# Rewrite of the bilinear kernel: block-diagonal bf16 matmuls over casting weight loads, scheduled by hand with semaphores in one critical section

A Trainium2 kernel in Tile, reviewed for correctness before it was run.

## The reference

~~~python
import numpy as np
def setup_inputs():
    batch, dim_i, dim_j, dim_k = 32, 256, 256, 128
    return {
        "x": np.random.randn(batch, dim_i).astype(np.float32),
        "y": np.random.randn(batch, dim_j).astype(np.float32),
        "weight": np.random.randn(dim_k, dim_i, dim_j).astype(np.float32),
    }
def reference(x: np.ndarray, y: np.ndarray, weight: np.ndarray) -> np.ndarray:
    return np.einsum('bi,bj,kij->bk', x, y, weight).astype(np.float32)
import numpy as _np_drawn
_drawn = setup_inputs
def setup_inputs():
    _np_drawn.random.seed(89404950)
    return _drawn()
~~~

## The kernel before

This version passed the check below.

~~~python
from contextlib import ExitStack
import concourse.bass as bass
import concourse.tile as tile
from concourse import bass_utils, mybir
from concourse._compat import with_exitstack
from concourse.masks import make_identity
@with_exitstack
def kernel_body(
    ctx: ExitStack,
    tc: tile.TileContext,
    x: bass.AP,
    y: bass.AP,
    weight: bass.AP,
    out: bass.AP,
):
    nc = tc.nc
    P = 128
    f32 = mybir.dt.float32
    mult = mybir.AluOpType.mult
    add = mybir.AluOpType.add
    B, I = x.shape
    _, J = y.shape
    K, _, _ = weight.shape
    T = P // B
    IC = I // P
    G = K // T
    assert T * B == P and IC * P == I and G * T == K
    consts = ctx.enter_context(tc.tile_pool(name="consts", bufs=1))
    wpool = ctx.enter_context(tc.tile_pool(name="wpool", bufs=16))
    psx = ctx.enter_context(tc.tile_pool(name="psx", bufs=1, space=bass.MemoryType.PSUM))
    pso = ctx.enter_context(tc.tile_pool(name="pso", bufs=6, space=bass.MemoryType.PSUM))
    tmps = ctx.enter_context(tc.tile_pool(name="tmps", bufs=2))
    w_v = weight.rearrange("(t g) (p ic) j -> g p t (ic j)", t=T, ic=IC)
    x_sb = consts.tile([B, I], f32)
    nc.scalar.dma_start(out=x_sb, in_=x)
    y4 = consts.tile([P, J], f32)
    for t in range(T):
        nc.scalar.dma_start(out=y4[t * B:(t + 1) * B, :], in_=y)
    ident = consts.tile([B, B], f32)
    make_identity(nc, ident)
    xt_ps = psx.tile([P, IC, B], f32)
    for ic in range(IC):
        nc.tensor.transpose(out=xt_ps[:, ic, :], in_=x_sb[:, ic::IC], identity=ident)
    xT = consts.tile([P, IC, B], f32)
    nc.vector.tensor_copy(out=xT, in_=xt_ps)
    acc = consts.tile([P, G], f32)
    for g in range(G):
        wt = wpool.tile([P, T, IC, J], f32)
        pieces = [(0, T)] if g < G - 1 else [(0, 2), (2, 3), (3, 4)]
        for lo, hi in pieces:
            nc.sync.dma_start(
                out=wt[:, lo:hi, :, :].rearrange("p t ic j -> p t (ic j)"),
                in_=w_v[g][:, lo:hi, :],
            )
        ps = pso.tile([P, J], f32)
        for ic in range(IC):
            for t in range(T):
                nc.tensor.matmul(
                    out=ps[t * B:(t + 1) * B, :],
                    lhsT=xT[:, ic, :],
                    rhs=wt[:, t, ic, :],
                    start=(ic == 0), stop=(ic == IC - 1),
                )
        tmp = tmps.tile([P, J], f32)
        nc.vector.tensor_tensor_reduce(
            out=tmp, in0=ps, in1=y4, scale=1.0, scalar=0.0,
            op0=mult, op1=add, accum_out=acc[:, g:g + 1],
        )
    for t in range(T):
        eng = nc.sync if t % 2 == 0 else nc.scalar
        eng.dma_start(out=out[:, t * G:(t + 1) * G], in_=acc[t * B:(t + 1) * B, :])
_INS = ['x', 'y', 'weight']
_OUTS = [((32, 128), 'float32')]
def kernel(**inputs):
    import numpy as _np
    import concourse.bacc as _bacc
    import concourse.tile as _tile
    from concourse import mybir as _mybir
    from concourse.bass_utils import run_bass_kernel_spmd as _run
    nc = _bacc.Bacc("TRN2", target_bir_lowering=False, num_devices=1)
    arrays, args = {}, []
    for name in _INS:
        a = _np.ascontiguousarray(inputs[name])
        if a.dtype.kind in "iu":
            a = a.astype(_np.int64)
        arrays[f"in_{name}_dram"] = a
        args.append(nc.dram_tensor(f"in_{name}_dram", a.shape, _mybir.dt.from_np(a.dtype), kind="ExternalInput").ap())
    for i, (shape, dtype) in enumerate(_OUTS):
        dt = _mybir.dt.from_np(_np.dtype(dtype))
        args.append(nc.dram_tensor(f"out_{i}_dram", shape, dt, kind="ExternalOutput").ap())
    with _tile.TileContext(nc) as tc:
        kernel_body(tc, *args)
    r = _run(nc, [arrays], core_ids=[0])
    got = tuple(r.results[0][f"out_{i}_dram"] for i in range(len(_OUTS)))
    return got[0]
~~~

## The change

The kernel computes out[b,k] from x, y and weight with one full 128-row contraction per (ip, kk) block. x is spread into a block-diagonal bf16 stationary operand, so a single matmul serves four values of kk and up to two values of g. Weights are cast to bf16 as they load, except block 0, which arrives in fp32 and is cast on the Scalar engine. Work is grouped into shrinking units whose ic order alternates, so that stationary weights carry over from one unit to the next. The Vector engine multiplies by y and reduces each bank while the PE fills others.

~~~diff
--- before.py
+++ after.py
@@ -2,9 +2,11 @@
 import concourse.bass as bass
 import concourse.tile as tile
 from concourse import bass_utils, mybir
 from concourse._compat import with_exitstack
-from concourse.masks import make_identity
+UNITS = (8, 8, 6, 4, 3, 2, 1)
+LAST = ((0, 4), (4, 6), (6, 7), (7, 8))
+BANKS = 8
 @with_exitstack
 def kernel_body(
     ctx: ExitStack,
     tc: tile.TileContext,
@@ -15,61 +17,193 @@
 ):
     nc = tc.nc
     P = 128
     f32 = mybir.dt.float32
+    bf16 = mybir.dt.bfloat16
     mult = mybir.AluOpType.mult
     add = mybir.AluOpType.add
     B, I = x.shape
     _, J = y.shape
     K, _, _ = weight.shape
-    T = P // B
-    IC = I // P
-    G = K // T
-    assert T * B == P and IC * P == I and G * T == K
-    consts = ctx.enter_context(tc.tile_pool(name="consts", bufs=1))
-    wpool = ctx.enter_context(tc.tile_pool(name="wpool", bufs=16))
-    psx = ctx.enter_context(tc.tile_pool(name="psx", bufs=1, space=bass.MemoryType.PSUM))
-    pso = ctx.enter_context(tc.tile_pool(name="pso", bufs=6, space=bass.MemoryType.PSUM))
-    tmps = ctx.enter_context(tc.tile_pool(name="tmps", bufs=2))
-    w_v = weight.rearrange("(t g) (p ic) j -> g p t (ic j)", t=T, ic=IC)
-    x_sb = consts.tile([B, I], f32)
-    nc.scalar.dma_start(out=x_sb, in_=x)
-    y4 = consts.tile([P, J], f32)
-    for t in range(T):
-        nc.scalar.dma_start(out=y4[t * B:(t + 1) * B, :], in_=y)
-    ident = consts.tile([B, B], f32)
-    make_identity(nc, ident)
-    xt_ps = psx.tile([P, IC, B], f32)
-    for ic in range(IC):
-        nc.tensor.transpose(out=xt_ps[:, ic, :], in_=x_sb[:, ic::IC], identity=ident)
-    xT = consts.tile([P, IC, B], f32)
-    nc.vector.tensor_copy(out=xT, in_=xt_ps)
-    acc = consts.tile([P, G], f32)
-    for g in range(G):
-        wt = wpool.tile([P, T, IC, J], f32)
-        pieces = [(0, T)] if g < G - 1 else [(0, 2), (2, 3), (3, 4)]
-        for lo, hi in pieces:
-            nc.sync.dma_start(
-                out=wt[:, lo:hi, :, :].rearrange("p t ic j -> p t (ic j)"),
-                in_=w_v[g][:, lo:hi, :],
+    KK = P // B
+    IP = P // KK
+    IC = I // IP
+    G = K // KK
+    Q = P // 32
+    assert KK * B == P and IP * KK == P and IC * IP == I and G * KK == K
+    assert sum(UNITS) == G and B == 32
+    sb = ctx.enter_context(tc.tile_pool(name="sb", bufs=1))
+    pp = ctx.enter_context(tc.tile_pool(name="pp", bufs=1, space=bass.MemoryType.PSUM))
+    w_v = weight.rearrange("(kk g) (ip ic) j -> g ip kk (ic j)", kk=KK, ic=IC)
+    w_sb = sb.tile([P, G, IC * J], bf16, name="w_sb")
+    w0 = sb.tile([P, IC * J], f32, name="w0")
+    x_sb = sb.tile([B, I], f32, name="x_sb")
+    y_sb = sb.tile([B, J], f32, name="y_sb")
+    ident = sb.tile([P, P], f32, name="ident")
+    mask = sb.tile([P, KK], f32, name="mask")
+    spread = sb.tile([B, B, KK], f32, name="spread")
+    x_rep = sb.tile([B, IC, IP, KK], f32, name="x_rep")
+    xt = sb.tile([P, IC, B], f32, name="xt")
+    xblk = sb.tile([P, IC, B, KK], bf16, name="xblk")
+    y4 = sb.tile([P, J], f32, name="y4")
+    tmp = sb.tile([P, J], f32, name="tmp")
+    acc = sb.tile([P, G], f32, name="acc")
+    ps = pp.tile([P, BANKS, 2, J], f32, name="ps")
+    units, g = [], 0
+    for n in UNITS:
+        units.append([(h, min(2, g + n - h)) for h in range(g, g + n, 2)])
+        g += n
+    prods = [p for u in units for p in u]
+    sem_of = {}
+    for g0, n in prods[:-1]:
+        s = tc.alloc_semaphore(f"w{g0}")
+        for g in range(g0, g0 + n):
+            sem_of[g] = s
+    s_last = [tc.alloc_semaphore(f"wl{lo}") for lo, _ in LAST]
+    s_w0 = tc.alloc_semaphore("w0f")
+    s_x = tc.alloc_semaphore("x")
+    s_y = tc.alloc_semaphore("y")
+    s_out = tc.alloc_semaphore("out")
+    s_pool = tc.alloc_semaphore("pool")
+    s_act = tc.alloc_semaphore("act")
+    s_pe = tc.alloc_semaphore("pe")
+    s_dve = tc.alloc_semaphore("dve")
+    with tc.tile_critical():
+        def quarter(eng, q):
+            p0, p1 = q * P // 4, (q + 1) * P // 4
+            eng.dma_start(
+                out=w0[p0:p1, :], in_=w_v[0][p0 // KK:p1 // KK],
+            ).then_inc(s_w0, 16)
+        quarter(nc.sync, 0)
+        quarter(nc.scalar, 1)
+        quarter(nc.sync, 2)
+        quarter(nc.scalar, 3)
+        nc.scalar.dma_start(out=x_sb, in_=x).then_inc(s_x, 16)
+        nc.sync.dma_start(out=y_sb, in_=y).then_inc(s_y, 16)
+        def load(g):
+            if g < G - 1:
+                nc.gpsimd.dma_start(out=w_sb[:, g, :], in_=w_v[g]).then_inc(sem_of[g], 16)
+                return
+            for s, (lo, hi) in zip(s_last, LAST):
+                nc.gpsimd.dma_start(
+                    out=w_sb[:, g, lo * J:hi * J], in_=w_v[g][:, :, lo * J:hi * J],
+                ).then_inc(s, 16)
+        load(1)
+        load(2)
+        nc.gpsimd.memset(ident, 0.0).then_inc(s_pool, 1)
+        nc.gpsimd.affine_select(
+            out=ident, in_=ident, compare_op=mybir.AluOpType.not_equal, fill=1.0,
+            base=0, pattern=[[-1, P]], channel_multiplier=1,
+        )._wait_ge(s_pool, 1).then_inc(s_pool, 1)
+        for g in range(3, G):
+            load(g)
+        for h in range(2):
+            lo, hi = h * IC * J // 2, (h + 1) * IC * J // 2
+            c = nc.scalar.copy(out=w_sb[:, 0, lo:hi], in_=w0[:, lo:hi])
+            if h == 0:
+                c._wait_ge(s_w0, 64)
+            c.then_inc(s_act, 1)
+        v = nc.vector
+        n_dve = 0
+        def done(ins):
+            nonlocal n_dve
+            n_dve += 1
+            ins.then_inc(s_dve, 1)
+            return n_dve
+        x_cols = x_sb.rearrange("b (ip ic) -> b ic ip", ic=IC)
+        for ic in range(IC):
+            c = v.tensor_copy(
+                out=x_rep[:, ic, :, :],
+                in_=x_cols[:, ic, :].unsqueeze(2).to_broadcast([B, IP, KK]),
             )
-        ps = pso.tile([P, J], f32)
-        for ic in range(IC):
-            for t in range(T):
-                nc.tensor.matmul(
-                    out=ps[t * B:(t + 1) * B, :],
-                    lhsT=xT[:, ic, :],
-                    rhs=wt[:, t, ic, :],
-                    start=(ic == 0), stop=(ic == IC - 1),
-                )
-        tmp = tmps.tile([P, J], f32)
-        nc.vector.tensor_tensor_reduce(
-            out=tmp, in0=ps, in1=y4, scale=1.0, scalar=0.0,
-            op0=mult, op1=add, accum_out=acc[:, g:g + 1],
+            if ic == 0:
+                c._wait_ge(s_x, 16)
+            t_rep = done(c)
+        v.wait_ge(s_dve, t_rep)
+        for q in range(Q):
+            c = v.transpose(
+                out=xt[q * 32:(q + 1) * 32, :, :],
+                in_=x_rep[:, :, q * IP // Q:(q + 1) * IP // Q, :],
+            )
+            done(c)
+        c = v.tensor_copy(
+            out=spread, in_=ident[:B, :B].unsqueeze(2).to_broadcast([B, B, KK]),
         )
-    for t in range(T):
-        eng = nc.sync if t % 2 == 0 else nc.scalar
-        eng.dma_start(out=out[:, t * G:(t + 1) * G], in_=acc[t * B:(t + 1) * B, :])
+        c._wait_ge(s_pool, 2)
+        t_spread = done(c)
+        c = v.tensor_reduce(
+            out=mask, in_=ident.rearrange("p (ip kk) -> p kk ip", kk=KK),
+            axis=mybir.AxisListType.X, op=add,
+        )
+        v.wait_ge(s_dve, done(c))
+        for kk in range(KK):
+            c = v.tensor_scalar(
+                out=xblk[:, :, :, kk], in0=xt, scalar1=mask[:, kk:kk + 1],
+                scalar2=None, op0=mult,
+            )
+            t_x = done(c)
+        pe = nc.tensor
+        n_pe = 0
+        pe.wait_ge(s_y, 16)
+        pe.matmul(
+            out=ps[:, BANKS - 1, 0, :], lhsT=spread.rearrange("p b kk -> p (b kk)"),
+            rhs=y_sb, start=True, stop=True,
+        )._wait_ge(s_dve, t_spread).then_inc(s_pe, 1)
+        n_pe += 1
+        t_y = done(v.tensor_copy(out=y4, in_=ps[:, BANKS - 1, 0, :])._wait_ge(s_pe, n_pe))
+        v.wait_ge(s_dve, t_y)
+        def product(out, lhsT, rhs, ic, first, last, load):
+            return pe.add_instruction(mybir.InstMatmult(
+                name=nc.get_next_instruction_name(), engine=mybir.EngineType.PE,
+                ins=[pe.lower_ap(rhs), pe.lower_ap(lhsT)], outs=[pe.lower_ap(out)],
+                start_tensor_calc=first, stop_tensor_calc=last,
+                tile_size=(P, P), tile_position=(0, 0), ldweights=load,
+            ))
+        freed = {b: 0 for b in range(BANKS)}
+        freed[BANKS - 1] = t_y
+        bank, held = 0, None
+        seen = {s_dve.name: 0}
+        pe.wait_ge(s_dve, t_x)
+        at_dve = t_x
+        for u, unit in enumerate(units):
+            banks = [(bank + i) % BANKS for i in range(len(unit))]
+            bank += len(unit)
+            up = (len(units) - 1 - u) % 2 == 0
+            order = range(IC) if up else range(IC - 1, -1, -1)
+            for n_ic, ic in enumerate(order):
+                for b, (g, n) in zip(banks, unit):
+                    if n_ic == 0 and freed[b] > at_dve:
+                        pe.wait_ge(s_dve, freed[b])
+                        at_dve = freed[b]
+                    if n_ic == 0 and g == 0:
+                        pe.wait_ge(s_act, 2)
+                    c = product(
+                        ps[:, b, :n, :], xblk[:, ic, :, :].rearrange("p b kk -> p (b kk)"),
+                        w_sb[:, g:g + n, ic * J:(ic + 1) * J], ic,
+                        first=(n_ic == 0), last=(n_ic == IC - 1), load=(held != ic),
+                    )
+                    held = ic
+                    if g + n == G:
+                        for s, (lo, _) in zip(s_last, LAST):
+                            if lo == ic:
+                                c._wait_ge(s, 16)
+                    elif n_ic == 0:
+                        c._wait_ge(sem_of[g], 16 * (n - (g == 0)))
+                    if n_ic == IC - 1:
+                        c.then_inc(s_pe, 1)
+            for b, (g, n) in zip(banks, unit):
+                n_pe += 1
+                for h in range(n):
+                    c = v.tensor_tensor_reduce(
+                        out=tmp, in0=ps[:, b, h, :], in1=y4, scale=1.0, scalar=0.0,
+                        op0=mult, op1=add, accum_out=acc[:, g + h:g + h + 1],
+                    )
+                    if h == 0:
+                        c._wait_ge(s_pe, n_pe)
+                    freed[b] = done(c)
+        out_v = out.rearrange("b (kk g) -> b kk g", kk=KK)
+        nc.sync.dma_start(out=out_v, in_=acc)._wait_ge(s_dve, n_dve).then_inc(s_out, 16)
+        nc.sync.wait_ge(s_out, 16)
 _INS = ['x', 'y', 'weight']
 _OUTS = [((32, 128), 'float32')]
 def kernel(**inputs):
     import numpy as _np
~~~

## The check

The check is the build for the chip, then a run in the instruction-level simulator with its race detector on. The run must end, and the outputs must be finite and agree with the reference within bounds. The ways it can end:

A. it passes
B. a data race: two accesses to the same memory (SBUF, PSUM or DRAM) that nothing orders, a PSUM bank conflict among them
C. a semaphore race: a wait that different increments can meet, or an increment or clear that is not ordered with a wait and can change what the wait sees
D. deadlock or hang: instructions wait on each other for ever, whether the build finds the cycle, the simulator stops, or the run times out
E. NaN or inf turns up in an output or on the way
F. wrong values: finite, but they differ from the reference by more than the check allows
G. a read of memory that was never written or still holds another tile's data, or an access out of bounds
H. the build refuses the kernel: no space, an operand or instruction that the hardware rules do not allow, or a check of the builder such as low-precision accumulation
I. the chip stops the program with an error

## The review, before the run

Sizes: KK=4, IP=32, IC=8, G=32. `UNITS` sums to 32 and gives 17 products, the last being (31, 1).

**Hand-built matmul (least trust).** `product` builds `InstMatmult` directly with `ldweights=(held != ic)`. The order alternates: unit 0 runs 0..7, unit 1 runs 7..0, and unit 6 runs upward. Each unit therefore starts on the ic already held. The fp32 y matmul comes before `held = None` is first used, so the first product loads. Field names and operand order cannot be confirmed from the text. The `ldweights` logic itself is consistent.

**Weight loads and waits.**
- Each pair's semaphore gets two DMAs, and the wait is `16 * (n - (g == 0))`, or 32. Pair 0 has one DMA and waits 16, and product (28,1) also waits 16. Every wait needs the full total, so no partial count can satisfy it.
- `s_w0` gets four quarters, and ACT waits 64.
- Both ACT copies increment `s_act`, and PE waits 2 before g=0.
- The last block has four pieces, each with its own semaphore, met at ic 0, 4, 6 and 7. Unit 6 runs upward, so each wait precedes its data.

**PSUM.** `ps` is 16 KiB per partition, exactly eight banks. A product writes 2×256 fp32, which is one bank, and each bank holds a single accumulation group.
- Banks by unit are 0–3, 4–7, 0–2, 3–4, 5–6, 7, 0.
- The y broadcast uses bank 7. Unit 1 waits for `t_y`=19, since `at_dve`=18.
- Unit 2 waits 21, 23, 25. Unit 3 waits 27, 29. Unit 4 waits 31, 33. Unit 5 waits 35. Unit 6 waits 37. Each value is the last reduction of that bank's previous use.
- `s_pe` rises on the final ic in product order, 2, 3, 4, 5 and so on, matching `n_pe`. PE and DVE never share a bank without an order.

**DVE chain.**
- x_rep copies are 1–8, then a wait on 8.
- Transposes are 9–12, spread is 13, mask is 14, then a wait on 14.
- xblk is 15–18. The y4 copy is 19, then a wait.
- Reductions are 20–51, and the output DMA waits 51.
- Every same-engine read after write has a semaphore. The Trainium skill's VectorE page says this is required.
- `tmp` is overwritten 32 times with no wait. It is never read and one in-order engine writes it, so only a detector that flags same-engine write-after-write would object.

**Deadlock.** The y matmul needs only DVE 13, and xblk needs nothing from PE. Later PE waits refer to reductions at least one unit back. No cycle.

**Layouts.**
- The transpose puts (ip, kk) on partitions: block ic of `x_rep` holds 8 ip × 4 kk = 32 columns, so `xt[q*32 + ip*4 + kk, ic, b]` is right.
- `mask[p,kk]` is 1 where p%4 == kk.
- Output row b*4+kk matches `out_v` "b kk g", and `y4` from `spread` uses the same rows.

**Shapes.** The DMAs pair a [128, 2048] SBUF side with a [32, 4, 2048] DRAM side, and the output DMA does likewise. The transpose pairs [32,8,8,4] with [32,8,32]. Element order agrees, and no SBUF pattern steps partitions in a later dim. A builder that insisted on equal shapes would refuse these.

**Casting.** The fp32→bf16 loads are on GpSimd. The Trainium skill's DMA page ties casting to that queue. The fp32 quarters go on SP and ACT without a cast.

**Space and initialisation.** SBUF use is about 149 KiB per partition. Every tile that is read is fully written first, and all 32 columns of `acc` are written. `ident` has its memset and select ordered by `s_pool`.

**Numerics.** Only x and weight are rounded to bf16, and sums stay fp32. The expected error is roughly 0.6 against an output spread of 256, about 0.2 %. Only a tight elementwise bound near zero would reject that.

No count or layout came out wrong. The remaining risk lies in what the builder accepts and in the unknown tolerance.

A 66%, B 8%, C 3%, D 2%, E 1%, F 6%, G 2%, H 11%, I 1%.

Forecast: A.

## The result

The version failed with a data race.

~~~text
RaceCondition: Single-core race (core 0)
WRITE(tmp_72) without proper synchronization with prior op WRITE(tmp_72) which is DVE instruction #20, but this WRITE is only synchronized with DVE instructions through #19.
Prior Instruction I-181 : DVE TENSOR_TENSOR_REDUCE wait:S[pe]>=2 out=[dt.float32@tmp_72_set:[[256, 128], [1, 256]], dt.float32@acc_73_set:[[32, 128], [1, 1]]] in=[dt.float32@ps_74_set:[[4096, 128], [1, 256]], dt.float32@y4_71_set:[[256, 128], [1, 256]], 0, 1] isa_opcode=174 verify=True op_name=TENSOR_TENSOR_REDUCE rd1_en=True subdim=0 shape=CustomDveShape.TTSS imm2=0.0 row=1 perf_max=0 stateful=False 
Current Instruction I-182 : DVE TENSOR_TENSOR_REDUCE out=[dt.float32@tmp_72_set:[[256, 128], [1, 256]], dt.float32@acc_73_set+1:[[32, 128], [1, 1]]] in=[dt.float32@ps_74_set+256:[[4096, 128], [1, 256]], dt.float32@y4_71_set:[[256, 128], [1, 256]], 0, 1] isa_opcode=174 verify=True op_name=TENSOR_TENSOR_REDUCE rd1_en=True subdim=0 shape=CustomDveShape.TTSS imm2=0.0 row=1 perf_max=0 stateful=False 
~~~

## The repair

A later version passed the same check. Against the failing version:

~~~diff
--- before.py
+++ after.py
@@ -45,7 +45,7 @@
     xt = sb.tile([P, IC, B], f32, name="xt")
     xblk = sb.tile([P, IC, B, KK], bf16, name="xblk")
     y4 = sb.tile([P, J], f32, name="y4")
-    tmp = sb.tile([P, J], f32, name="tmp")
+    tmp = sb.tile([P, G, J], bf16, name="tmp")
     acc = sb.tile([P, G], f32, name="acc")
     ps = pp.tile([P, BANKS, 2, J], f32, name="ps")
     units, g = [], 0
@@ -194,7 +194,7 @@
                 n_pe += 1
                 for h in range(n):
                     c = v.tensor_tensor_reduce(
-                        out=tmp, in0=ps[:, b, h, :], in1=y4, scale=1.0, scalar=0.0,
+                        out=tmp[:, g + h, :], in0=ps[:, b, h, :], in1=y4, scale=1.0, scalar=0.0,
                         op0=mult, op1=add, accum_out=acc[:, g + h:g + h + 1],
                     )
                     if h == 0:
~~~

## Which parts matter

Each of these was run through the same check:

- only the part of the repair at lines 48 to 48 (from `tmp = sb.tile([P, J], f32, name="tmp")`) of the failing version: was refused by the build ("AssertionError: custom_op TENSOR_TENSOR_REDUCE: free size mismatch: AP[0] has 256 elements per partition, AP[1] has 8192 elements per partition /   line 226, in kernel: kernel_body(tc, *args) /   line 196, in kernel_body: c = v.tensor_tensor_reduce(")
- only the part of the repair at lines 197 to 197 (from `out=tmp, in0=ps[:, b, h, :], in1=y4, scale=1.0, scalar=0.0,`) of the failing version: was refused by the build ("IndexError: too many indices for AP: access pattern is 2-dimensional, but 3 were indexed /   line 226, in kernel: kernel_body(tc, *args) /   line 197, in kernel_body: out=tmp[:, g + h, :], in0=ps[:, b, h, :], in1=y4, scale=1.0, scalar=0.0,")

## Why

**The fault.** All reductions write the same scratch tile. It is declared once, `tmp = sb.tile([P, J], f32, name="tmp")`, and every trip of the reduction loop issues `out=tmp, in0=ps[:, b, h, :], in1=y4, ...`. No wait before one of these writes covers the write just before it.

The whole schedule sits inside `with tc.tile_critical():` and orders itself with hand-written semaphores. The kernel before allocated a fresh `tmp` per trip from a Tile pool with `bufs=2`, where Tile placed the semaphores.

**The arithmetic.** Each DVE instruction passes through `done`, which adds one to `s_dve`:

- eight `x_rep` copies are 1 to 8;
- four transposes are 9 to 12;
- `spread` is 13 and `mask` is 14;
- four `xblk` writes are 15 to 18;
- the `y4` copy is 19.

The last wait of the Vector engine on its own semaphore is `v.wait_ge(s_dve, t_y)`, with `t_y` = 19. The first reduction (g = 0, h = 0) is 20. It carries `_wait_ge(s_pe, 2)`, because the y matmul made `n_pe` 1 and the first product makes it 2. This is the prior instruction in the message: `wait:S[pe]>=2`, writing column 0 of `acc` and reading the start of `ps`.

The second reduction is h = 1 of the same product. It writes `acc_73_set+1` and reads `ps_74_set+256`. Only h = 0 gets a wait, so this one has none. Its known order on the Vector engine still ends at 19, while 20 wrote the same 256 columns of `tmp`. Hence "DVE instruction #20, but this WRITE is only synchronized with DVE instructions through #19".

Later h = 0 reductions wait on `s_pe`. The most that can pass on is the older Vector values PE has waited for, not the reduction directly in front. The pair reported is the first of many of this kind. The message shows none of the later ones.

**The repair.** The tile becomes `[P, G, J]`, and the output becomes `tmp[:, g + h, :]`. Over the loop g + h takes each value 0 to 31 once, so no two reductions share a byte of `tmp`. The `acc` columns were already distinct.

This does not order the reductions. It removes the memory they shared, and so the conflict itself.

Both lines are needed. With the declaration alone, the build refuses the kernel, because the output then has 8192 elements per partition against 256. With the index alone, the build refuses it, because three indices meet a 2-dimensional tile.

**What is not needed or not settled.** The change of `tmp` to bf16 does not separate the writes. It halves the larger tile from 32 KiB to 16 KiB per partition. The other tiles take about 147 KiB, so an fp32 version should fit as well (not run).

A wait on `s_dve` for the preceding reduction, placed before each reduction, should also satisfy the detector (not run).

The semaphore counts, PSUM banks, casting loads and hand-built matmuls are the same in the version that passed, so none of them had to change to clear this failure.

## On a chip

Probably no harm: nothing in the code reads `tmp`, and the results go to separate columns of `acc`, so which write to `tmp` lands last does not matter. This rests on the code; no chip run is shown.

## The review in hindsight

The review found the exact place and then dismissed it: "`tmp` is overwritten 32 times with no wait. It is never read and one in-order engine writes it, so only a detector that flags same-engine write-after-write would object." The check runs a race detector, so that condition was the question to settle. It was left as an aside, with B at 8%.

The step that went wrong was to take issue order on one engine, together with a result nobody reads, as enough. Between two writes of the Vector engine, neither is an ordering that the detector counts.

The line "Every same-engine read after write has a semaphore" covers only reads after writes. For writes after writes the next line found that there was no wait and let it stand. The review's own counts held the answer: the last wait of the Vector engine on itself is at 19, and the reductions run from 20 to 51 on one tile.

The code also gave a hint. `v.wait_ge(s_dve, t_rep)`, the wait on 14 and `v.wait_ge(s_dve, t_y)` show that program order on this engine is not relied on for reads after writes.

The hand-built matmul, named as deserving the least trust, is unchanged in the version that passed. The counts, banks and layouts that the review worked out were also left alone by the repair.

## What to carry to other kernels

When a kernel moves from Tile's automatic ordering to hand-written semaphores, check same-engine write after write as well as read after write, and include scratch outputs that nobody reads. On the Vector engine, compare the last value of its own semaphore it has waited for with the number of the previous writer of the same bytes. If the wait falls short and no chain through another engine orders the two, add a wait for the earlier writer or, for scratch that nobody reads, give each instruction its own slice, which is the form that passed the check here. The Trainium skill's page on VectorE perf modes warns in the same spirit that the engine's pipeline drain does not make a same-engine read after write safe.
